# A change to a kernel

A Trainium2 kernel in Tile. Each change is traced through the code before it is run; then its result is given, and at the end why.

## The inputs

From the reference program:

~~~python
D_MODEL = 1024
BATCH = 1
SEQ = 256
DEPTH = 2
HEAD_DIM = 64
ATT_HEADS = D_MODEL // HEAD_DIM
ATT_WIDTH = ATT_HEADS * HEAD_DIM
ROT_DIM = HEAD_DIM // 4
ROPE_THETA = 500000.0
DILATED_PATTERNS = ((128, 1), (512, 4), (2048, 16))
MAX_REACH = 2048
Q_BLOCK = 128
SSM_WIDTH = D_MODEL // 2
SSM_GROUP = 16
SSM_GROUPS = SSM_WIDTH // SSM_GROUP
SSM_STATE = 64
POOL_WIDTH = 2 * D_MODEL
POOL_WINDOWS = (2, 4, 8, 16)
POOL_GROUP = POOL_WIDTH // len(POOL_WINDOWS)
EVEN_IN = 4 * ATT_WIDTH + 2 * SSM_WIDTH
EVEN_OUT = ATT_WIDTH + SSM_WIDTH
ODD_IN = 2 * POOL_WIDTH
N_EVEN = (DEPTH + 1) // 2
N_ODD = DEPTH // 2
RMS_EPS = 1e-6
RET_HEAD_DIM = 128
RET_WIDTH = D_MODEL // 2
RET_HEADS = RET_WIDTH // RET_HEAD_DIM
HGRN_HEAD_DIM = 128
HGRN_WIDTH = D_MODEL - RET_WIDTH
HGRN_HEADS = HGRN_WIDTH // HGRN_HEAD_DIM
MIX_WIDTH = RET_WIDTH + HGRN_WIDTH
IN_WIDTHS = [RET_WIDTH] * 4 + [HGRN_WIDTH] * 5
IN_COLS = sum(IN_WIDTHS)
RET_CHUNK = 128
HGRN_CHUNK = 64
ROPE_BASE = 10000.0
def setup_inputs(seed=0):
    out = dict(first_inputs(seed))
    for name, value in second_inputs(seed + 1).items():
        if name != "x":
            out[name + "_2"] = value
    return out
def setup_inputs(seed=0):
    import zlib
    import numpy as np
    out = dict(_drawn_inputs(seed))
    spreads = {}
    factors = {'ssm_a_re': 8.0,
     'ssm_glu_b': 5.917,
     'norm1_g_2': 2.822,
     'ret_norm_g_2': 6.363,
     'hgrn_norm_g_2': 6.573,
     'lower_bounds_2': 8.0,
     'norm2_g_2': 4.292,
     'final_norm_g_2': 2.832}
    for name, (base, spread) in spreads.items():
        noise = np.random.default_rng([zlib.crc32(name.encode()), seed]).standard_normal(out[name].shape)
        drawn = base * np.exp(spread * noise) if base else spread * noise
        out[name] = __import__('jax').numpy.asarray(drawn.astype(out[name].dtype))
    for name, factor in factors.items():
        out[name] = (out[name] * factor).astype(out[name].dtype)
    return out
~~~

## The kernel

This version passes the check below. Parts that the changes do not touch are left out, as marked.

~~~python
import math
from contextlib import ExitStack
import numpy as np
import concourse.bass as bass
import concourse.tile as tile
from concourse import mybir
from concourse._compat import with_exitstack
F32 = mybir.dt.float32
F32R = mybir.dt.float32r
BF16 = mybir.dt.bfloat16
I32 = mybir.dt.int32
U8 = mybir.dt.uint8
AF = mybir.ActivationFunctionType
OP = mybir.AluOpType
MAGIC = 12582912.0
EPS = 1e-6
D = 1024
T = 256
LEVELS = (1, 2, 4, 8, 16, 32, 64)
class Space:
    def __init__(self, *sizes):
        self.sizes = sizes
        self.log = []
        self.plan = None
        self.hook = None
        self.at = 0
    def event(self, *e):
        self.log.append(e)
    def take(self, n, region):
        k = self.at
        self.at += 1
        self.event("take", k, n, region)
        return k, (self.plan[0][k] if self.plan else 0)
    def give(self, k):
        self.event("give", k)
        if self.hook:
            self.hook()
    def place(self, order=(), size_of=None):
# ... lines 39 to 56 left out
        for r, size in enumerate(self.sizes):
            live, boxes = [], [(-1, -1, 0, 0)] + (gaps if r else [])
            for k, (t, n, reg) in take.items():
                if reg != r:
                    continue
                live = [x for x in live if x[2] > t]
                at = 0
                for a, b, _ in sorted(live):
                    if a - at >= n:
                        break
                    at = max(at, b)
                assert at + n <= size, ("no space", r, at + n)
                live.append((at, at + n, end.get(k, last)))
                addr[k] = at
                boxes.append((t, end.get(k, last), at, at + n))
            B.append(np.array(boxes, dtype=np.int64))
        waddr, when = {}, {}
        nxt = 0
        def room(r, n, t, d, grid):
            size = self.sizes[r]
            busy = sorted((x[2], x[3]) for x in B[r][(B[r][:, 0] < d) & (B[r][:, 1] > t)])
            spots = [size - n] + [a - n for a, _ in reversed(busy)]
            if grid:
                spots = list(range(size - n, -1, -BLOCK)) + (spots if grid == 1 else [])
            for a in spots:
                if 0 <= a <= size - n and not any(x < a + n and a < y for x, y in busy):
                    return a
            return None
        for t in range(last):
            while nxt < len(order):
                w = order[nxt]
                n, d = size_of(w), done[w]
                for r in range(len(self.sizes)):
                    spot = room(r, n, t, d, GRID.get(w[0], 0))
                    if spot is not None:
                        break
                else:
                    assert used[w] > t, ("weight does not fit", w)
                    break
                waddr[w] = (r, spot)
                when.setdefault(t, []).append(w)
                B[r] = np.vstack([B[r], [[t, d, spot, spot + n]]])
                nxt += 1
        return addr, waddr, when
class Buf:
    def __init__(self, space, region, ap, shape, dt):
        self.space, self.base = space, ap
        self.n = int(np.prod(shape))
        self.k, self.a = space.take(self.n, region)
        self.set(shape, dt)
    def set(self, shape, dt):
        self.ap = view(self.base[:, self.a:self.a + self.n], shape, dt)
    def __getitem__(self, k):
        return self.ap[k]
    def free(self):
        self.space.give(self.k)
def view(ap, shape, dt):
    if dt is not F32 and dt is not F32R:
        ap = ap.bitcast(dt)
    if len(shape) > 1:
        names = "abcdefg"[:len(shape)]
        ap = ap.rearrange("p (%s) -> p %s" % (" ".join(names), " ".join(names)),
                          **{k: s for k, s in zip(names[1:], shape[1:])})
    return ap
TUNE = dict(ssm=0.8, h0=0.55, h1=1.0, pr=0, pl=0, hg=2.0, rs=0.3, ro=1.0, pre=3)
KM = 2
BLOCK = 2048
GRID = dict(w_gate_2=2, w_up_2=2, w_down_2=2, w_out_2=2, even_w_in=1, even_w_out=1, odd_w_in=1, odd_w_out=1, w_in_2=1)
SLAB = 32 * 1024
RSLAB = 14 * 1024 + 512
@with_exitstack
def tile_net(ctx, tc, A, out, phases, space, rspace):
    nc = tc.nc
    const = ctx.enter_context(tc.tile_pool(name="const", bufs=1))
    rpool = ctx.enter_context(tc.tile_pool(name="rpool", bufs=1))
    small = ctx.enter_context(tc.tile_pool(name="small", bufs=4))
    psum = ctx.enter_context(tc.tile_pool(name="psum", bufs=4, space=bass.MemoryType.PSUM))
    slab = const.tile([128, SLAB], F32, name="slab")
    second = [None, 0]
    ring = []
    def second_is(dt):
        if dt is F32R and second[1] is not dt:
            second[:] = [rpool.tile([128, RSLAB], F32R, tag="second", name="rslab"), dt]
            ring[:] = [[Buf(rspace, 0, second[0], [512], F32R) for _ in range(4)] for _ in range(2)]
        elif dt is F32:
            for b in sum(ring, []):
                b.free()
            second[:] = [rpool.tile([128, RSLAB], F32, tag="second", name="mslab"), dt]
            space.event("open")
            pump()
    def act(shape, dt=F32):
        if dt is F32R:
            return Buf(rspace, 0, second[0], shape, dt)
        if second[1] is F32:
            return Buf(space, 1, second[0], shape, dt)
        return Buf(space, 0, slab, shape, dt)
    def mm():
        return psum.tile([128, 512], F32, tag="mm", name="mm", bufs=4)
    def ax():
        return psum.tile([128, 512], F32, tag="ax", name="ax", bufs=4)
    held = []
    def work(shape, dt=F32):
        b = act(shape, dt)
        held.append(b)
        return b.ap
    W = {}
    def w_src(item):
        name, idx, lay, r0, r1, c0, c1 = item
        a = A[name]
        if lay == "pack":
            return a
        for k in idx:
            a = a[k]
        if lay == "pk":
            return a.rearrange("(p k) f -> p k f", p=128)[:, r0:r1, c0:c1]
        if lay == "kp":
            return a.rearrange("(k p) f -> p k f", p=128)[:, r0:r1, c0:c1]
        return a.rearrange("g (k p) f -> p g k f", p=128)[:, r0:r1]
    def pump():
        if space.plan is None:
            return
        _, waddr, when = space.plan
        for t in sorted(when):
            if t >= len(space.log):
                break
            for item in when.pop(t):
                src = w_src(item)
                shape = list(src.shape[1:])
                n = int(np.prod(shape))
                r, a = waddr[item]
                W[item] = view((second[0] if r else slab)[:, a:a + n], shape, F32)
                nc.sync.dma_start(W[item], src)
    space.hook = pump
    def weight(item):
        space.event("use", item)
        if space.plan is None:
            src = w_src(item)
            shape = list(src.shape[1:])
            return view(slab[:, 0:int(np.prod(shape))], shape, F32)
        pump()
        return W[item]
    def done(item):
        space.event("done", item)
        pump()
    def pack(name, w=None):
        w = weight(pack_item(name)) if w is None else w
        r, at = {}, 0
        for nm, shape in PACKS[name][0]:
            n = int(np.prod(shape))
            r[nm] = view(w[:, at:at + n], list(shape), F32)
            at += n
        return r
    bg = []
    def strand(g, rate):
        bg.append([g, rate, 0.0])
    def tick():
        for b in list(bg):
            b[2] += b[1]
            while b[2] >= 1.0:
                b[2] -= 1.0
                try:
                    next(b[0])
                except StopIteration:
                    bg.remove(b)
                    break
    def drain(*gs):
        while bg:
            tick()
        for g in gs:
            for _ in g:
                pass
    cnt = [0]
    pre = []
    def presplit(ph):
        if ph not in phases:
            return
        item = FIRST[ph]
        w = weight(halves(item)[0])
        for j in range(TUNE["pre"]):
            pre.append(split_(w[:, j, :]))
    def split(w):
        if pre:
            return pre.pop(0)
        if TUNE["pr"]:
            with tc.high_priority(TUNE["pr"]):
                return split_(w)
        return split_(w)
    def split_(w):
        n = w.shape[-1]
        hi, lo = (r[cnt[0] % 4].ap for r in ring)
        nc.scalar.activation(hi, w, AF.Copy)
        cnt[0] += 1
        e = nc.gpsimd if TUNE["pl"] and cnt[0] % TUNE["pl"] == 0 else nc.vector
        e.tensor_tensor(lo, w, hi, op=OP.subtract)
        return hi, lo
    def proj_tok(w, ks, xs, ps, first, last):
        for j, k in enumerate(ks):
            hi, lo = split(w[:, j, :])
            for i in range(2):
                s = slice(i * 128, i * 128 + 128)
                st, sp = first and j == 0, last and j == len(ks) - 1
                nc.tensor.matmul(ps[i], lhsT=xs[0][:, k, s], rhs=hi, start=st, stop=False)
                nc.tensor.matmul(ps[i], lhsT=xs[1][:, k, s], rhs=hi, start=False, stop=False)
                nc.tensor.matmul(ps[i], lhsT=xs[0][:, k, s], rhs=lo, start=False, stop=sp)
            tick()
    def proj_T(w, ks, xs, ps, first=True, last=True):
        for j, k in enumerate(ks):
            hi, lo = split(w[:, j, :])
            for c in range(4):
                o = ps[c // 2].rearrange("p (a t) -> p a t", a=2)[:, c % 2, :]
                s = slice(c * 128, c * 128 + 128)
                st = first and j == 0 and c % 2 == 0
                sp = last and j == len(ks) - 1
                nc.tensor.matmul(o, lhsT=hi[:, s], rhs=xs[0][:, k, :], start=st, stop=False, skip_group_check=True)
                nc.tensor.matmul(o, lhsT=hi[:, s], rhs=xs[1][:, k, :], start=False, stop=False, skip_group_check=True)
                nc.tensor.matmul(o, lhsT=lo[:, s], rhs=xs[0][:, k, :], start=False, stop=sp, skip_group_check=True)
            tick()
    def halves(item):
        name, idx, lay, r0, r1, c0, c1 = item
        m = (r0 + r1) // 2
        return [(name, idx, lay, r0, m, c0, c1), (name, idx, lay, m, r1, c0, c1)]
    def dense_tok(item, xs):
        ps = [mm(), mm()]
        for n, h in enumerate(halves(item)):
            proj_tok(weight(h), range(h[3], h[4]), xs, ps, n == 0, n == 1)
            done(h)
        return ps
    def dense_T(item, xs, ps):
        for n, h in enumerate(halves(item)):
            proj_T(weight(h), range(h[3], h[4]), xs, ps, n == 0, n == 1)
            done(h)
        return ps
    def dense_rows(item, xs, k0, ps, first, last):
        two = halves(item)
        w = [weight(h) for h in two]
        def part(n, j, hf):
            proj_tok(w[n][:, j:j + 1, hf * 512:hf * 512 + 512], [k0 + 2 * n + j], xs, [ps[0][hf], ps[1][hf]],
                     first and n == 0 and j == 0, last and n == 1 and j == 1)
        if last:
            for m in range(8):
                part(m // 2 % 2, m % 2, m // 4)
            for h in two:
                done(h)
        else:
            for m in range(8):
                part(m // 4, m // 2 % 2, m % 2)
                if m % 4 == 3:
                    done(two[m // 4])
    def sink(n):
        return small.tile([128, n], BF16, tag="sink", name="sink", bufs=1)
    def rstd_from(ss, n, width):
        v = small.tile([128, n], F32, tag=f"rv{n}", name="rv")
        nc.vector.tensor_scalar(v, ss, 1.0 / width, EPS, op0=OP.mult, op1=OP.add)
        r = small.tile([128, n], F32, tag=f"rr{n}", name="rr")
        nc.gpsimd.tensor_tensor(r, v, mhalf[:, 0:1].to_broadcast([128, n]), op=OP.pow)
        return r
    stats = []
    def rstd_of(ss):
        v = small.tile([128, 2], F32, tag="rv2", name="rv")
        nc.vector.scalar_tensor_tensor(v, ss[:, 0:2], EPS, ss[:, 2:4], op0=OP.add, op1=OP.add)
        r = small.tile([128, 2], F32, tag="rr2", name="rr")
        nc.gpsimd.tensor_tensor(r, v, mhalf[:, 0:1].to_broadcast([128, 2]), op=OP.pow)
        return r
    def square(acc, d, dve=False):
        if dve:
            nc.vector.scalar_tensor_tensor(sink(512), d, 1.0 / D, d, op0=OP.mult, op1=OP.mult, accum_out=acc)
        else:
            nc.scalar.activation(sink(512), d, AF.Square, scale=1.0 / 32, accum_out=acc)
    def x_piece(i, h, dve=False):
        if not stats:
            stats.append(small.tile([128, 4], F32, tag="xss", name="xss"))
        square(stats[0][:, 2 * h + i:2 * h + i + 1], xr[:, i, 512 * h:512 * h + 512], dve)
    def x_stats():
        if not stats:
            for h in range(2):
                for i in range(2):
                    x_piece(i, h, i == 1)
        return rstd_of(stats.pop())
    def x_add(i, h, y):
        s = slice(512 * h, 512 * h + 512)
        nc.vector.tensor_tensor(xr[:, i, s], xr[:, i, s], y, op=OP.add)
        x_piece(i, h)
    def diag(r):
        dg = [small.tile([128, 128], F32, tag="diag", name="diag", bufs=2) for _ in range(2)]
        for i in range(2):
            nc.vector.tensor_scalar(dg[i], ident, r[:, i:i + 1], None, op0=OP.mult)
        return dg
    def turned(gain, dg):
        hi = act([8, 256], F32R)
        lo = act([8, 256], F32R)
        for g in range(4):
            p = ax().rearrange("p (a t) -> p a t", a=2)
            for a in range(2):
                k = 2 * g + a
                for i in range(2):
                    nc.tensor.matmul(p[:, a, i * 128:i * 128 + 128], lhsT=xr[:, i, 128 * k:128 * k + 128], rhs=dg[i],
                                     start=True, stop=True, skip_group_check=True)
            for a in range(2):
                k = 2 * g + a
                nc.scalar.activation(hi[:, k, :], p[:, a, :], AF.Copy, scale=gain[:, k:k + 1])
                nc.vector.scalar_tensor_tensor(lo[:, k, :], p[:, a, :], gain[:, k:k + 1], hi[:, k, :],
                                               op0=OP.mult, op1=OP.subtract)
        return hi, lo
    def norm_T(gain):
        return turned(gain, diag(x_stats()))
    def raw_T(gain):
        xs = turned(gain, (ident, ident))
        return xs, x_stats()
    def silu2(outp, ps, shape):
        b = act([512])
        t = b.ap
        tv = t if len(shape) == 1 else t.rearrange("p (a b) -> p a b", a=shape[0])
        nc.scalar.activation(tv, ps, AF.Tanh, scale=0.5)
        nc.vector.scalar_tensor_tensor(outp, tv, 1.0, ps, op0=OP.add, op1=OP.mult)
        b.free()
    def post_add(ps, row):
        ss = small.tile([128, 4], F32, tag="yss", name="yss")
        t = work([4, 512])
        for h in range(2):
            for i in range(2):
# ... lines 377 to 381 left out
        for h in range(2):
            for i in range(2):
                s = slice(512 * h, 512 * h + 512)
                nc.vector.scalar_tensor_tensor(xr[:, i, s], t[:, 2 * h + i], r[:, i:i + 1], xr[:, i, s],
                                               op0=OP.mult, op1=OP.add)
                x_piece(i, h)
    xr = const.tile([128, 2, D], F32, name="xr")
    nc.sync.dma_start(xr, A["x"][0].rearrange("(i p) d -> p i d", p=128))
    ident = const.tile([128, 128], F32, name="ident")
    nc.gpsimd.dma_start(ident, A["ident"])
    gtile = const.tile([128, PACKS["pG"][1]], F32, name="gtile")
    gains = pack("pG", gtile)
    ones = const.tile([128, 128], F32, name="ones")
    nc.gpsimd.memset(ones, 1.0)
    mhalf = const.tile([128, 1], F32, name="mhalf")
    nc.vector.memset(mhalf, -0.5)
    def phase_A():
        V, G, S = nc.vector, nc.gpsimd, nc.scalar
# ... lines 400 to 405 left out
        def s16():
            return work([16])
        def vexp(x):
            y, n, r, u, o = s16(), s16(), s16(), s16(), s16()
# ... lines 410 to 424 left out
        V.tensor_tensor(th, aim, dt, op=OP.mult)
        V.tensor_scalar(n, th, 1.0 / (2 * math.pi), MAGIC, op0=OP.mult, op1=OP.add)
        V.tensor_scalar(n, n, MAGIC, None, op0=OP.subtract)
# ... lines 428 to 433 left out
        phi, ph, pl = s16(), s16(), s16()
# ... lines 435 to 437 left out
        V.tensor_scalar(ph, phi, big, big, op0=OP.add, op1=OP.subtract)
        V.tensor_tensor(pl, phi, ph, op=OP.subtract)
        V.tensor_tensor(t0, are, dt, op=OP.mult)
        rho = vexp(t0)
        def sincos(so, co, f, tmp):
            S.activation(so, f, AF.Sin, scale=6.2831845)
            S.activation(tmp, f, AF.Abs)
            S.activation(co, tmp, AF.Sin, scale=-6.2831845, bias=hpi[:, 0:1])
        hpi = work([1])
        V.memset(hpi, math.pi / 2)
        def chunk(col):
            return ("even_w_in", (0,), "kp", 0, 8, col, col + 512)
# ... lines 450 to 456 left out
            def table1(ct):
                f0, f1 = act([4, 256]), act([4, 256])
                for jj in range(4):
                    S.activation(f0[:, jj], trow, AF.Copy, scale=ph[:, 4 * ct + jj:4 * ct + jj + 1])
                V.tensor_scalar(f1.ap, f0.ap, MAGIC, MAGIC, op0=OP.add, op1=OP.subtract)
                f0v, f1v = (x.ap.rearrange("p a t -> p (a t)") for x in (f0, f1))
                G.tensor_tensor(f0v, f0v, f1v, op=OP.subtract)
                G.tensor_tensor(f1.ap, trow[:, None, :].to_broadcast([128, 4, 256]),
                                pl[:, 4 * ct:4 * ct + 4, None].to_broadcast([128, 4, 256]), op=OP.mult)
                G.tensor_tensor(f0v, f0v, f1v, op=OP.add)
                tab[ct] = (f0, f1)
            def table2(ct):
                f0, f1 = tab[ct]
                f0v, f1v = (x.ap.rearrange("p a t -> p (a t)") for x in (f0, f1))
                V.tensor_scalar(f1.ap, f0.ap, MAGIC, MAGIC, op0=OP.add, op1=OP.subtract)
                G.tensor_tensor(f0v, f0v, f1v, op=OP.subtract)
            def table3(ct):
                f0, f1 = tab[ct]
                sn, cs = act([4, 256]), act([4, 256])
                sincos(sn.ap, cs.ap, f0.ap, f1.ap)
                f0.free()
                f1.free()
                bp = act([2, 4, 128])
                for m, b in enumerate((b_re, b_im)):
                    G.tensor_tensor(bp[:, m].rearrange("p j (h n) -> p (j h) n", h=2),
                                    b[:, ct, :][:, None, :].to_broadcast([128, 8, 64]),
                                    bmask[:, :, None].to_broadcast([128, 8, 64]), op=OP.mult)
                tab[ct] = (sn, cs, bp)
            def rot(ct, jj):
                sn, cs, _ = tab[ct]
                return (x[:, jj][:, None, :].to_broadcast([128, 2, 256]) for x in (cs, sn))
            def enter(ct, jj):
                pb = ax().rearrange("p (a t) -> p a t", a=2)
                for m in range(2):
                    nc.tensor.matmul(pb[:, m, :], lhsT=tab[ct][2][:, m, jj], rhs=uT[:, ct, :], start=True, stop=True,
                                     skip_group_check=True)
                cb, sb = rot(ct, jj)
                ra, rb = act([2, 256]), act([2, 256])
                V.tensor_tensor(ra.ap, pb, cb, op=OP.mult)
                V.tensor_tensor(rb.ap, pb, sb, op=OP.mult)
                G.tensor_tensor(ra[:, 0], ra[:, 0], rb[:, 1], op=OP.add)
                G.tensor_tensor(ra[:, 1], ra[:, 1], rb[:, 0], op=OP.subtract)
                pend[ct, jj] = (ra, rb)
# ... lines 500 to 619 left out
        def qk_chunk(c, isq, dst):
            col = (0 if isq else 1024) + 512 * c
            ps = dense_tok(chunk(col), xs)
            for i in range(2):
# ... lines 624 to 629 left out
                t = [small.tile([128, 8, 8], F32, tag=f"rp{m}", name=f"rp{m}", bufs=2) for m in range(4)]
# ... lines 631 to 641 left out
        def v_chunk(c, dst):
            col = 2048 + 512 * c
            ps = dense_tok(chunk(col), xs)
            for i in range(2):
                S.activation(dst[:, i], ps[i], AF.Copy, scale=0.5)
        def gT_chunk(col, dst):
            ps = dense_T(chunk(col), xs, [mm(), mm()])
            for a in range(2):
                silu2(dst[:, 2 * a:2 * a + 2, :], ps[a].rearrange("p (a t) -> p a t", a=2), [2])
        def heads(qT, kT, vt, sgT, mo):
            nb = k2["nbias"]
            sc, tr = {}, {}
            def scores(ct, hh):
# ... lines 655 to 657 left out
                st = small.tile([128, 6], F32, tag="hst", name="hst")
# ... lines 659 to 674 left out
            def turn(ct, hh):
                pt = ax()
                s = sc.pop((ct, hh))
                for m in range(3):
                    nc.tensor.transpose(pt[:, 128 * m:128 * m + 128], s[:, 128 * m:128 * m + 128], ident)
                s.free()
                s = act([384])
                S.activation(s.ap, pt[:, 0:384], AF.Copy)
                tr[ct, hh] = s
# ... lines 684 to 712 left out
        def group(c, rest):
            qT, kT = act([4, 256]), act([4, 256])
            qk_chunk(c, True, qT)
            qk_chunk(c, False, kT)
            vt = act([2, 512])
            v_chunk(c, vt)
            sgT = act([4, 256])
            gT_chunk(3072 + 512 * c, sgT)
            mo = (act([4, 256], F32R), act([4, 256], F32R))
            return heads(qT, kT, vt, sgT, mo), mo
# ... lines 723 to 745 left out
    def phase_B():
        V = nc.vector
# ... lines 748 to 753 left out
        def axs():
            return [ax(), ax()]
# ... lines 756 to 774 left out
        def out_mm(g, z):
            item = ("odd_w_out", (0,), "kp", 4 * g, 4 * g + 4, 0, 1024)
            dense_rows(item, z, 0, yp, g == 0, g == 3)
            z[0].free()
            z[1].free()
# ... lines 780 to 822 left out
    def phase_C(L):
        V, G = nc.vector, nc.gpsimd
# ... lines 825 to 829 left out
        rh = small.tile([128, 2], F32, tag="rh", name="rh")
        V.tensor_scalar(rh, rx, 0.5, None, op0=OP.mult)
        rhv = small.tile([128, 2], F32, tag="rhv", name="rhv")
# ... lines 833 to 846 left out
        def chunk(n):
            return ("w_in_2", (L,), "kp", 0, 8, 512 * n, 512 * n + 512)
        def tok(n):
            return dense_tok(chunk(n), xs)
        lfh, lfl, kTT = [], [], []
        for d, n in enumerate((5, 6)):
# ... lines 853 to 856 left out
            for i in range(2):
                nc.scalar.activation(kk[:, i], ps[i], AF.Tanh, scale=rh[:, i:i + 1])
                if L == 0:
                    nc.scalar.activation(e[:, i], ps[i], AF.Abs, scale=rx[:, i:i + 1])
                    V.tensor_scalar(z[:, i], ps[i], rx[:, i:i + 1], 0.0, op0=OP.mult, op1=OP.min)
                else:
                    V.tensor_scalar(e[:, i], ps[i], rx[:, i:i + 1], -44.0, op0=OP.mult, op1=OP.max)
            nc.scalar.activation(e.ap, e.ap, AF.Exp, scale=-1.0)
# ... lines 865 to 868 left out
            V.tensor_tensor(z.ap, z.ap, e.ap, op=OP.subtract)
            nc.scalar.activation(lh.ap, z.ap, AF.Copy)
            V.tensor_tensor(ll.ap, z.ap, lh.ap, op=OP.subtract)
            V.tensor_scalar(kk.ap, kk.ap, -0.5, 0.5, op0=OP.mult, op1=OP.add)
            if L:
                V.tensor_tensor(kk.ap, kk.ap, lb[:, None, :].to_broadcast([128, 2, 512]), op=OP.mult)
            for i in range(2):
                p = ax().rearrange("p (c t) -> p c t", c=4)
                for m in range(4):
                    nc.tensor.transpose(p[:, m, :], kk[:, i, m * 128:m * 128 + 128], ident)
                nc.scalar.activation(kt[:, :, i * 128:i * 128 + 128], p, AF.Copy)
            z.free()
            kk.free()
# ... lines 882 to 888 left out
        qTT = act([4, 256])
        ps = dense_T(chunk(4), xs, [mm(), mm()])
        pr = ax()
        dg = diag(rx)
        for i in range(2):
            nc.tensor.matmul(pr[:, 128 * i:128 * i + 128], lhsT=ones, rhs=dg[i], start=True, stop=True,
                             skip_group_check=True)
        rrow = act([256])
        nc.scalar.activation(rrow.ap, pr[:, 0:256], AF.Copy)
        for a in range(2):
            q = act([2, 256])
# ... lines 900 to 909 left out
        PT = [act([4, 256]) for _ in range(2)]
# ... lines 911 to 914 left out
        def hgrn():
            for i in range(2):
                zs = []
                for hp in range(2):
                    E = []
                    for m in range(4):
                        e = act([2, 512])
                        for hh in range(2):
                            h = 2 * hp + hh
                            lh, ll = (lfh[0], lfl[0]) if m < 2 else (lfh[1], lfl[1])
                            p = ax()
                            s = slice(h * 128, h * 128 + 128)
                            nc.tensor.matmul(p, lhsT=lh[:, i, s], rhs=mf[:, m, 64 * i:64 * i + 512], start=True, stop=False)
                            nc.tensor.matmul(p, lhsT=ll[:, i, s], rhs=mf[:, m, 64 * i:64 * i + 512], start=False, stop=True)
# ... lines 929 to 931 left out
                    zk, zq = act([2, 7, 128]), act([2, 7, 128])
                    hs = slice(2 * hp, 2 * hp + 2)
                    ts = slice(i * 128, i * 128 + 128)
                    for m, (src, dst, half) in enumerate(((kTT[0], zk, 0), (qTT, zq, 1), (kTT[1], zk, 1), (qTT, zq, 0))):
                        for l, B in enumerate(LEVELS):
# ... lines 937 to 940 left out
                        yield
                    zf, zb = (zk128, zq128) if i == 0 else (zq128, zk128)
                    sf, sb = (kTT[0], qTT) if i == 0 else (qTT, kTT[1])
                    for m in range(2):
                        tq = slice(i * 128 + 64 * m, i * 128 + 64 * m + 64)
                        G.tensor_tensor(zf[:, hs, tq], E[m][:, :, 448 * i:448 * i + 64], sf[:, hs, tq], op=OP.mult)
                        G.tensor_tensor(zb[:, hs, tq], E[2 + m][:, :, 448 * i:448 * i + 64], sb[:, hs, tq], op=OP.mult)
# ... lines 948 to 954 left out
                    for hh in range(2):
                        nc.tensor.matmul(p[:, 128 * hh:128 * hh + 128], lhsT=kd[:, hh], rhs=qTT[:, 2 * hp + hh, ts],
                                         start=True, stop=True, skip_group_check=True)
                    dst = PT[i][:, hs, ts]
                    nc.scalar.activation(dst, p[:, 0:256].rearrange("p (h t) -> p h t", h=2), AF.Copy)
                    kd.free()
                    for l in range(7):
                        p = ax()
                        for hh in range(2):
                            nc.tensor.matmul(p[:, 128 * hh:128 * hh + 128], lhsT=zk[:, hh, l], rhs=zq[:, hh, l],
                                             start=True, stop=True, skip_group_check=True)
                        V.copy_predicated(dst, mk.bitcast(I32)[:, l, :][:, None, :].to_broadcast([128, 2, 128]),
                                          p[:, 0:256].rearrange("p (h t) -> p h t", h=2))
# ... lines 968 to 974 left out
            for j in range(2):
                p = ax()
                for h in range(4):
                    o = 1 - j
                    nc.tensor.matmul(p[:, 128 * h:128 * h + 128], lhsT=zk128[:, h, j * 128:j * 128 + 128],
                                     rhs=zq128[:, h, o * 128:o * 128 + 128], start=True, stop=True,
                                     skip_group_check=True)
                nc.scalar.activation(PT[j][:, :, o * 128:o * 128 + 128], p.rearrange("p (h t) -> p h t", h=4), AF.Copy)
            yield
        def hgrn_out():
            for i in range(2):
                p = ax()
                for h in range(4):
                    s = slice(h * 128, h * 128 + 128)
                    for j in range(2):
                        nc.tensor.matmul(p[:, s], lhsT=PT[j][:, h, i * 128:i * 128 + 128], rhs=hv[:, j, s],
                                         start=(j == 0), stop=(j == 1), skip_group_check=True)
                ss = small.tile([128, 1], F32, tag="hss", name="hss")
                nc.scalar.activation(sink(512), p, AF.Square, accum_out=ss)
# ... lines 994 to 1000 left out
        def to_mix(a, i, c0, g):
# ... lines 1002 to 1004 left out
            p = ax().rearrange("p (c t) -> p c t", c=4)
            ts = slice(i * 128, i * 128 + 128)
            for m in range(4):
                nc.tensor.transpose(p[:, m, :], a[:, m * 128:m * 128 + 128], ident)
            b = act([4, 128])
            V.scalar_tensor_tensor(b.ap, p, 0.5, g[:, :, None].to_broadcast([128, 4, 128]), op0=OP.mult, op1=OP.mult)
            nc.scalar.activation(mxh[:, c0:c0 + 4, ts], b.ap, AF.Copy)
            V.tensor_tensor(mxl[:, c0:c0 + 4, ts], b.ap, mxh[:, c0:c0 + 4, ts], op=OP.subtract)
            b.free()
        def silu_tok(n, dst):
            ps = tok(n)
            for i in range(2):
                t = act([512])
                nc.scalar.activation(t.ap, ps[i], AF.Tanh, scale=rh[:, i:i + 1])
                V.scalar_tensor_tensor(dst[:, i], t.ap, 1.0, ps[i], op0=OP.add, op1=OP.mult)
                t.free()
        strand(hgrn(), TUNE["hg"])
        pvs = tok(7)
        for i in range(2):
            nc.scalar.activation(hv[:, i], pvs[i], AF.Copy, scale=rhv[:, i:i + 1])
        def rope(n):
            ps = tok(n)
            xT = act([4, 256])
            for i in range(2):
                a, b = act([512]), act([512])
                t, t2 = act([4, 64]), act([4, 64])
                nc.scalar.activation(a.ap, ps[i], AF.Copy, scale=rx[:, i:i + 1])
                av = a.ap.rearrange("p (h c d) -> p h c d", c=2, d=64)
                bv = b.ap.rearrange("p (h c d) -> p h c d", c=2, d=64)
# ... lines 1034 to 1042 left out
                for m in range(4):
                    nc.tensor.transpose(p[:, m, :], b[:, m * 128:m * 128 + 128], ident)
                nc.scalar.activation(xT[:, :, i * 128:i * 128 + 128], p, AF.Copy)
                for x in (t, t2, a, b):
                    x.free()
# ... lines 1048 to 1052 left out
        RP = []
        dec = pack(f"pD{L}")["decay"]
        def ret_scores():
            RP.extend(act([4, 256]) for _ in range(2))
            for h in range(4):
                p = ax().rearrange("p (j t) -> p j t", j=2)
                for j in range(2):
                    nc.tensor.matmul(p[:, j, :], lhsT=rT[1][:, h, j * 128:j * 128 + 128], rhs=rT[0][:, h, :],
                                     start=True, stop=True, skip_group_check=True)
                for j in range(2):
                    V.tensor_tensor(RP[j][:, h, :], p[:, j, :], dec[:, h, j, :], op=OP.mult)
# ... lines 1064 to 1067 left out
        def ret_out():
            for i in range(2):
                p = ax()
                for h in range(4):
                    s = slice(h * 128, h * 128 + 128)
                    for j in range(2):
                        nc.tensor.matmul(p[:, s], lhsT=RP[j][:, h, i * 128:i * 128 + 128], rhs=rv[:, j, s],
                                         start=(j == 0), stop=(j == 1), skip_group_check=True)
                ss = small.tile([128, 4], F32, tag="ss4", name="ss4")
                a = act([4, 128])
# ... lines 1078 to 1094 left out
        for i in range(2):
            nc.scalar.activation(rv[:, i], ps[i], AF.Copy, scale=rx[:, i:i + 1])
        strand(ret_out(), TUNE["ro"])
        silu_tok(8, sgh)
        xs[0].free()
        xs[1].free()
        drain(hgrn_out())
        for b in PT + RP + [hv, zk128, zq128, sgh, sgr, rv]:
            b.free()
        pump()
        ps = [[mm(), mm()], [mm(), mm()]]
        for k in range(2):
            item = ("w_out_2", (L,), "kp", 4 * k, 4 * k + 4, 0, 1024)
            dense_rows(item, mix, 4 * k, ps, k == 0, k == 1)
        mix[0].free()
        mix[1].free()
        for h in range(2):
            for i in range(2):
                x_add(i, h, ps[i][h])
    def phase_M(L):
        V, G = nc.vector, nc.gpsimd
        second_is(F32)
        gain, wr = gains[f"norm2_g{L}"], gains[f"w_router{L}"]
        i32, tri = gains["iota32"], gains["tri"]
        V.tensor_tensor(wr, wr, gains[f"norm2_r{L}"][:, :, None].to_broadcast([128, 8, 32]), op=OP.mult)
        xT = act([8, 256])
        pl = ax()
        def logits(k):
            c = slice(32 * (k % 4), 32 * (k % 4) + 32)
            nc.tensor.matmul(pl[c, 0:256], lhsT=wr[:, k, :], rhs=xT[:, k, :], start=(k < 4), stop=(k > 3),
                             skip_group_check=True)
        for g in range(4):
            p = mm().rearrange("p (a t) -> p a t", a=2)
            for a in range(2):
                for i in range(2):
                    k = 2 * g + a
                    nc.tensor.transpose(p[:, a, i * 128:i * 128 + 128], xr[:, i, 128 * k:128 * k + 128], ident)
            if g < 3:
                nc.scalar.activation(xT[:, 2 * g:2 * g + 2, :], p, AF.Copy)
            else:
                V.tensor_copy(xT[:, 2 * g:2 * g + 2, :], p)
            if g == 2:
                for k in range(4):
                    logits(k)
        for k in range(4, 8):
            logits(k)
        r = x_stats()
        xT.free()
        lg = work([256])
        V.tensor_copy(lg, pl[:, 0:256])
        pt = ax()
        for i in range(2):
            nc.tensor.matmul(pt[:, 16 * i:16 * i + 16], lhsT=lg[:, 128 * i:128 * i + 128], rhs=gains["join"],
                             start=True, stop=True, skip_group_check=True)
        ptv = pt[:, 0:32].rearrange("p (i e) -> p i e", i=2)
        mx = small.tile([128, 2], F32, tag="mx", name="mx")
        V.tensor_reduce(mx, ptv, axis=mybir.AxisListType.X, op=OP.max)
        V.scalar_tensor_tensor(mx, mx, -1.0, r, op0=OP.mult, op1=OP.mult)
        af = small.tile([128, 2, 16], F32, tag="af", name="af", bufs=1)
        sm = small.tile([128, 2], F32, tag="sm", name="sm")
        for i in range(2):
            nc.scalar.activation(af[:, i], ptv[:, i], AF.Exp, scale=r[:, i:i + 1], bias=mx[:, i:i + 1],
                                 accum_out=sm[:, i:i + 1])
        V.reciprocal(sm, sm)
        V.tensor_tensor(af, af, sm[:, :, None].to_broadcast([128, 2, 16]), op=OP.mult)
        pa = ax()
        for i in range(2):
            nc.tensor.transpose(pa[0:16, 128 * i:128 * i + 128], af[:, i], ident)
        at = work([256])[0:16]
        V.tensor_copy(at, pa[0:16, 0:256])
        wk = work([256])[0:16]
        src = at
        for k in range(4):
            m8 = small.tile([16, 8], F32, tag="m8", name="m8")
            V.max(out=m8, in_=src)
            V.match_replace(out=wk, in_to_replace=m8, in_values=src, imm_value=-1.0)
            src = wk
        pp = ax()
        for i in range(2):
            nc.tensor.transpose(pp[:, 16 * i:16 * i + 16], wk[:, 128 * i:128 * i + 128], ident[0:16, 0:16])
        sel = small.tile([128, 2, 16], F32, tag="sel", name="sel", bufs=1)
        V.tensor_scalar(sel, pp[:, 0:32].rearrange("p (i e) -> p i e", i=2), 0.0, None, op0=OP.is_lt)
        pc = ax()
        nc.tensor.matmul(pc[:, 0:32], lhsT=tri, rhs=sel.rearrange("p i e -> p (i e)"), start=True, stop=False,
                         skip_group_check=True)
        nc.tensor.matmul(pc[:, 16:32], lhsT=ones, rhs=sel[:, 0], start=False, stop=True, skip_group_check=True)
        pos = small.tile([128, 2, 16], F32, tag="pos", name="pos", bufs=1)
        V.tensor_tensor(pos, pc[:, 0:32].rearrange("p (i e) -> p i e", i=2), sel, op=OP.mult)
        xe = act([8, 512])
        def gather(gr, e0, e1, ks):
            n, m = 32 * (e1 - e0), len(ks)
            p = ax()
            for j, k in enumerate(ks):
                for i in range(2):
                    nc.tensor.matmul(p[:, n * j:n * j + n], lhsT=xr[:, i, k::8], rhs=gr[:, i, :],
                                     start=(i == 0), stop=(i == 1), skip_group_check=True)
            d = xe[:, ks[0]:ks[0] + m, 32 * e0:32 * e1]
            if m == 1 and ks[0] % 2:
                nc.scalar.activation(d[:, 0], p[:, 0:n], AF.Copy, scale=gain[:, ks[0]:ks[0] + 1])
            else:
                V.tensor_tensor(d, p[:, 0:n * m].rearrange("p (k c) -> p k c", k=m),
                                gain[:, ks[0]:ks[0] + m, None].to_broadcast([128, m, n]), op=OP.mult)
        g0 = act([2, 4, 32])
        V.tensor_tensor(g0.ap, pos[:, :, 0:4, None].to_broadcast([128, 2, 4, 32]),
                        i32[:, None, None, :].to_broadcast([128, 2, 4, 32]), op=OP.is_equal)
        V.tensor_tensor(g0.ap, g0.ap, r[:, :, None, None].to_broadcast([128, 2, 4, 32]), op=OP.mult)
        g0v = g0.ap.rearrange("p i e c -> p i (e c)")
        gather(g0v, 0, 4, range(0, 2))
        gather(g0v, 0, 4, range(2, 4))
        ohs = act([2, 16, 32])
        gr = act([2, 16, 32])
        af5 = small.tile([128, 2, 16], F32, tag="af5", name="af5", bufs=1)
        V.tensor_scalar(af5, af, 0.5, None, op0=OP.mult)
        for i in range(2):
            V.tensor_tensor(ohs[:, i], pos[:, i, :, None].to_broadcast([128, 16, 32]),
                            i32[:, None, :].to_broadcast([128, 16, 32]), op=OP.is_equal)
            G.tensor_tensor(gr[:, i], ohs[:, i], r[:, i:i + 1, None].to_broadcast([128, 16, 32]), op=OP.mult)
            G.tensor_tensor(ohs[:, i], ohs[:, i], af5[:, i, :, None].to_broadcast([128, 16, 32]), op=OP.mult)
        grv = gr.ap.rearrange("p i e c -> p i (e c)")
        yb = act([1024])
        G.memset(yb.ap, 0.0)
        y = None
        for e in range(16):
            es = slice(32 * e, 32 * e + 32)
            pgu = []
            for nm in ("w_gate_2", "w_up_2"):
                p = ax()
                for k0 in range(0, 8, KM):
                    if e == 0 and nm == "w_gate_2" and k0 < 4:
                        gather(g0v, 0, 4, range(k0 + 4, k0 + 6))
                    item = (nm, (L, e), "pk", k0, k0 + KM, 0, 1024)
                    w = weight(item)
                    for k in range(KM):
                        for c in range(4):
                            kk = k0 + k
                            nc.tensor.matmul(p[32 * c:32 * c + 32, 0:256], lhsT=xe[:, kk, es],
                                             rhs=w[:, k, 256 * c:256 * c + 256], start=(kk == 0), stop=(kk == 7),
                                             skip_group_check=True)
                    done(item)
                pgu.append(p)
            if e == 0:
                g0.free()
            if e == 2:
                for k in range(8):
                    gather(grv[:, :, 128:512], 4, 16, [k])
                gr.free()
            t, h = act([256]), act([256])
            nc.scalar.activation(t.ap, pgu[0][:, 0:256], AF.Tanh, scale=0.5)
            V.scalar_tensor_tensor(t.ap, t.ap, 1.0, pgu[0][:, 0:256], op0=OP.add, op1=OP.mult)
            V.tensor_tensor(h.ap, t.ap, pgu[1][:, 0:256], op=OP.mult)
            p = ax()
            for a in range(2):
                nc.tensor.transpose(p[:, 128 * a:128 * a + 128], h[:, 128 * a:128 * a + 128], ident)
            hT = act([2, 128])
            V.tensor_copy(hT.ap, p[:, 0:256].rearrange("p (a t) -> p a t", a=2))
            t.free()
            h.free()
            p = ax()
            for k0 in range(0, 8, KM):
                item = ("w_down_2", (L, e), "kp", k0, k0 + KM, 0, 1024)
                w = weight(item)
                for k in range(KM):
                    kf = k0 + k
                    cc, a = kf // 2, kf % 2
                    for c in range(4):
                        nc.tensor.matmul(p[32 * c:32 * c + 32, 0:256], lhsT=hT[:, a, 32 * cc:32 * cc + 32],
                                         rhs=w[:, k, 256 * c:256 * c + 256], start=(kf == 0), stop=(kf == 7),
                                         skip_group_check=True)
                done(item)
            hT.free()
            b = yb
            for c in range(4):
                q = slice(32 * c, 32 * c + 32)
                if c % 2:
                    nc.scalar.activation(b[q, 256 * c:256 * c + 256], p[q, 0:256], AF.Copy)
                else:
                    V.tensor_copy(b[q, 256 * c:256 * c + 256], p[q, 0:256])
            p = ax()
            for i in range(2):
                for c in range(4):
                    nc.tensor.matmul(p[32 * c:32 * c + 32, 128 * i:128 * i + 128], lhsT=ohs[:, i, e, :], rhs=ident,
                                     start=True, stop=True, skip_group_check=True)
            sT = act([256])
            nc.scalar.activation(sT.ap, p[:, 0:256], AF.Copy)
            if y is None:
                y = [[mm(), mm()], [mm(), mm()]]
            for i in range(2):
                for hf in range(2):
                    nc.tensor.matmul(y[i][hf], lhsT=sT[:, 128 * i:128 * i + 128], rhs=b[:, 512 * hf:512 * hf + 512],
                                     start=(e == 0), stop=(e == 15))
            sT.free()
        for hf in range(2):
            for i in range(2):
                x_add(i, hf, y[i][hf])
        for b in [yb, xe, ohs] + held:
            b.free()
        held[:] = []
        space.event("close")
    for ph in phases:
        pump()
        if ph == ("B" if "B" in phases else phases[0]):
            nc.scalar.dma_start(gtile, A["pG"])
        for b in held:
            b.free()
        held[:] = []
        if ph[0] in "ABC":
            second_is(F32R)
        if ph == "A":
            phase_A()
        elif ph == "B":
            phase_B()
        elif ph[0] == "C":
            phase_C(int(ph[1]))
        elif ph[0] == "M":
            phase_M(int(ph[1]))
        elif ph == "F":
            frow = pack("pF")["final_norm_g"]
            r = x_stats()
            for i in range(2):
                nc.vector.scalar_tensor_tensor(xr[:, i], xr[:, i], r[:, i:i + 1], frow, op0=OP.mult, op1=OP.mult)
                nc.sync.dma_start(out[0, i * 128:i * 128 + 128, :], xr[:, i])
            done(pack_item("pF"))
    if phases[-1] != "F":
        nc.sync.dma_start(out[0].rearrange("(i p) d -> p i d", p=128), xr)
def pack_item(name):
    return (name, (), "pack", 0, 0, 0, 0)
def _packs():
    p = {}
    p["pA"] = [("pre_norm0", (8,)), ("ssm_a_re", (16,)), ("ssm_a_im", (16,)), ("ssm_log_dt", (16,)), ("trow", (256,)),
               ("ssm_b_re", (4, 64)), ("ssm_b_im", (4, 64)), ("ssm_c_re", (16, 16)), ("ssm_c_im", (16, 16)),
               ("bmask", (8,)), ("ssm_d", (4,)), ("ssm_glu_b", (4,)), ("ropc", (2, 8)), ("rops", (2, 8))]
    p["pA2"] = [("nbias", (384,)), ("post_norm0", (1024,))]
    p["pB"] = [("pre_norm1", (8,)), ("pool_scale", (16,)), ("icnt", (4, 16)), ("post_norm1", (1024,))]
    for L in range(2):
        p[f"pE{L}"] = [("hmat", (4, 576))] + ([("lower0", (512,)), ("lower1", (512,))] if L else [])
        p[f"pH{L}"] = [("hmask", (7, 128))]
        p[f"pR{L}"] = [("rotc", (2, 64)), ("rots", (2, 64))]
        p[f"pD{L}"] = [("decay", (4, 2, 256))]
    p["pG"] = [("iota32", (32,)), ("tri", (128,)), ("join", (16,))]
    for L in range(2):
        p["pG"] += [(f"norm1_g{L}", (8,)), (f"ret_norm_g{L}", (4,)), (f"hgrn_norm_g{L}", (4,)),
                    (f"norm2_g{L}", (8,)), (f"norm2_r{L}", (8,)), (f"w_router{L}", (8, 32))]
    p["pF"] = [("final_norm_g", (1024,))]
    return {k: (v, sum(int(np.prod(s)) for _, s in v)) for k, v in p.items()}
PACKS = _packs()
# ... lines 1340 to 1370 left out
def _split_items(p):
    for ph in "ABC":
        for k in [k for k in p if k[0] == ph]:
            r = []
            for w in p[k]:
                name, idx, lay, r0, r1, c0, c1 = w
                if lay in ("pk", "kp") and name != "ssm_glu_w":
                    m = (r0 + r1) // 2
                    r += [(name, idx, lay, r0, m, c0, c1), (name, idx, lay, m, r1, c0, c1)]
                else:
                    r.append(w)
            p[k] = r
    return p
PLAN = _split_items(_plan())
FIRST = {"B": ("odd_w_in", (0,), "kp", 0, 8, 0, 512)}
FIRST.update({f"C{L}": ("w_in_2", (L,), "kp", 0, 8, 2560, 3072) for L in range(2)})
PHASES = ("A", "B", "C0", "M0", "C1", "M1", "F")
def w_floats(item):
    name, idx, lay, r0, r1, c0, c1 = item
    if lay == "pack":
        return PACKS[name][1]
    return (r1 - r0) * (2048 if lay == "g" else c1 - c0)
def build(nc, aps, out, phases):
    import concourse.bacc as bacc
    space = Space(SLAB, RSLAB)
    nc0 = bacc.Bacc("TRN2", target_bir_lowering=False, num_devices=1)
    aps0 = {k: nc0.dram_tensor(a.tensor.name, a.shape, F32, kind="ExternalInput").ap() for k, a in aps.items()}
    out0 = nc0.dram_tensor("out0", out.shape, F32, kind="ExternalOutput").ap()
    tc0 = tile.TileContext(nc0)
    tc0.__enter__()
    rspace = Space(RSLAB)
    tile_net(tc0, aps0, out0, phases, space, rspace)
    order = [w for ph in phases for w in PLAN[ph]]
    real, rreal = Space(SLAB, RSLAB), Space(RSLAB)
    real.plan = space.place(order, w_floats)
    rreal.plan = rspace.place()
    with tile.TileContext(nc) as tc:
        tile_net(tc, aps, out, phases, real, rreal)
def _constants():
# ... lines 1410 to 1418 left out
    def tiles(a):
        return np.ascontiguousarray(a.reshape(2, 128, -1).transpose(1, 0, 2))
# ... lines 1421 to 1441 left out
    for l, B in enumerate(LEVELS):
# ... lines 1443 to 1445 left out
        mid2 = (second // B) * B
        cs = slice(64 * l + 64, 64 * l + 128)
        hm[0, :, cs] = (r > first[None]) & (r < mid1[None])
        hm[1, :, cs] = (r >= mid2[None]) & (r <= second[None])
        hm[2, :, cs] = (r >= mid2[None]) & (r < second[None])
        hm[3, :, cs] = (r >= first[None]) & (r < mid1[None])
        same = (s[:, None] // (2 * B)) == (s[None, :] // (2 * B))
# ... lines 1453 to 1462 left out
def joined(a, name):
    return np.concatenate([a[k].reshape(128, -1) for k, _ in PACKS[name][0]], axis=1)
def _layout(inputs):
    a = {k: np.ascontiguousarray(v) for k, v in inputs.items()}
    def states(v):
        return np.ascontiguousarray(v[0].reshape(16, 2, 64).transpose(1, 2, 0).reshape(128, 16))
# ... lines 1469 to 1475 left out
    def every(v):
        return np.broadcast_to(v.reshape(1, -1), (128, v.size))
# ... lines 1478 to 1501 left out
def kernel(**inputs):
# ... lines 1503 to 1507 left out
    for name, a in arrays.items():
        feed[f"in_{name}_dram"] = a
        aps[name] = nc.dram_tensor(f"in_{name}_dram", a.shape, mybir.dt.from_np(a.dtype), kind="ExternalInput").ap()
    out = nc.dram_tensor("out_0_dram", (1, T, D), F32, kind="ExternalOutput").ap()
# ... lines 1512 to 1515 left out
~~~

## The check

Each version is built for the chip and then run in the instruction-level simulator with its race detector on. The run must end, and the outputs must be finite and agree with the reference within bounds. A version can fail by a data race, a semaphore race, a deadlock, NaN or inf, wrong values, a read of memory that it has not written, or a refusal by the build. The simulator fills memory that was never written with NaN and refuses most reads of bytes that still belong to an earlier tile. Tile gives a tile its slot at its first write; tiles of one tag take their slots in the order in which the code first writes them, while other ready work may be reordered; a deadlock over slots is found when the kernel is built. The race detector takes semaphore waits and drains, with what follows from them, as order. Queue order serves between TensorE's matmuls and transposes, except in the row-tile case below; on another engine it does not order a compute instruction's write after an earlier compute instruction's read, whatever the distance. It also counts as data races, when nothing orders them, two engines on one PSUM bank and 32-partition quadrant, reads included; two matmuls from different row tiles of one tiling mode into one bank and quadrant; and two Pool instructions in which different Q7 cores both read or both write the same 16 partitions, the cores being counted from each operand's start partition. A wait on an engine's compute instruction covers its earlier compute instructions. Most reads of SBUF or PSUM bytes last written under another tensor's name are refused, padding included.

## Change 1, to the kernel above

~~~diff
--- before.py
+++ after.py
@@ -122,7 +122,7 @@
 KM = 2
 BLOCK = 2048
 GRID = dict(w_gate_2=2, w_up_2=2, w_down_2=2, w_out_2=2, even_w_in=1, even_w_out=1, odd_w_in=1, odd_w_out=1, w_in_2=1)
-SLAB = 32 * 1024
+SLAB = 31 * 1024
 RSLAB = 14 * 1024 + 512
 @with_exitstack
 def tile_net(ctx, tc, A, out, phases, space, rspace):
@@ -1140,12 +1140,13 @@
             logits(k)
         r = x_stats()
         xT.free()
-        lg = work([256])
-        V.tensor_copy(lg, pl[:, 0:256])
+        lg = act([256])
+        V.tensor_copy(lg.ap, pl[:, 0:256])
         pt = ax()
         for i in range(2):
             nc.tensor.matmul(pt[:, 16 * i:16 * i + 16], lhsT=lg[:, 128 * i:128 * i + 128], rhs=gains["join"],
                              start=True, stop=True, skip_group_check=True)
+        lg.free()
         ptv = pt[:, 0:32].rearrange("p (i e) -> p i e", i=2)
         mx = small.tile([128, 2], F32, tag="mx", name="mx")
         V.tensor_reduce(mx, ptv, axis=mybir.AxisListType.X, op=OP.max)
@@ -1160,9 +1161,9 @@
         pa = ax()
         for i in range(2):
             nc.tensor.transpose(pa[0:16, 128 * i:128 * i + 128], af[:, i], ident)
-        at = work([256])[0:16]
+        bufs = [act([256]) for _ in range(2)]
+        at, wk = (b[0:16] for b in bufs)
         V.tensor_copy(at, pa[0:16, 0:256])
-        wk = work([256])[0:16]
         src = at
         for k in range(4):
             m8 = small.tile([16, 8], F32, tag="m8", name="m8")
@@ -1172,6 +1173,8 @@
         pp = ax()
         for i in range(2):
             nc.tensor.transpose(pp[:, 16 * i:16 * i + 16], wk[:, 128 * i:128 * i + 128], ident[0:16, 0:16])
+        for b in bufs:
+            b.free()
         sel = small.tile([128, 2, 16], F32, tag="sel", name="sel", bufs=1)
         V.tensor_scalar(sel, pp[:, 0:32].rearrange("p (i e) -> p i e", i=2), 0.0, None, op0=OP.is_lt)
         pc = ax()
@@ -1211,8 +1214,6 @@
             G.tensor_tensor(gr[:, i], ohs[:, i], r[:, i:i + 1, None].to_broadcast([128, 16, 32]), op=OP.mult)
             G.tensor_tensor(ohs[:, i], ohs[:, i], af5[:, i, :, None].to_broadcast([128, 16, 32]), op=OP.mult)
         grv = gr.ap.rearrange("p i e c -> p i (e c)")
-        yb = act([1024])
-        G.memset(yb.ap, 0.0)
         y = None
         for e in range(16):
             es = slice(32 * e, 32 * e + 32)
@@ -1262,13 +1263,8 @@
                                          skip_group_check=True)
                 done(item)
             hT.free()
-            b = yb
-            for c in range(4):
-                q = slice(32 * c, 32 * c + 32)
-                if c % 2:
-                    nc.scalar.activation(b[q, 256 * c:256 * c + 256], p[q, 0:256], AF.Copy)
-                else:
-                    V.tensor_copy(b[q, 256 * c:256 * c + 256], p[q, 0:256])
+            yv = act([256])
+            V.tensor_copy(yv.ap, p[:, 0:256])
             p = ax()
             for i in range(2):
                 for c in range(4):
@@ -1277,18 +1273,22 @@
             sT = act([256])
             nc.scalar.activation(sT.ap, p[:, 0:256], AF.Copy)
             if y is None:
-                y = [[mm(), mm()], [mm(), mm()]]
-            for i in range(2):
-                for hf in range(2):
-                    nc.tensor.matmul(y[i][hf], lhsT=sT[:, 128 * i:128 * i + 128], rhs=b[:, 512 * hf:512 * hf + 512],
-                                     start=(e == 0), stop=(e == 15))
+                y = [mm() for _ in range(4)]
+            for c in range(4):
+                q = slice(32 * c, 32 * c + 32)
+                for i in range(2):
+                    nc.tensor.matmul(y[c][:, 256 * i:256 * i + 256], lhsT=sT[q, 128 * i:128 * i + 128], rhs=yv[q, :],
+                                     start=(e == 0 and i == 0), stop=(e == 15), skip_group_check=True)
+            yv.free()
             sT.free()
-        for hf in range(2):
-            for i in range(2):
-                x_add(i, hf, y[i][hf])
-        for b in [yb, xe, ohs] + held:
+        for c in range(4):
+            d = xr[:, :, 256 * c:256 * c + 256]
+            V.tensor_tensor(d, d, y[c].rearrange("p (i d) -> p i d", i=2), op=OP.add)
+            if c % 2:
+                for i in range(2):
+                    x_piece(i, c // 2)
+        for b in [xe, ohs]:
             b.free()
-        held[:] = []
         space.event("close")
     for ph in phases:
         pump()
~~~

### Trace

1. The hunks, in the diff's order.
   - `SLAB` goes from 32768 to 31744 floats per partition, which is 4096 bytes less in region 0.
   - `lg` becomes an `act` buffer, freed after the two `join` matmuls.
   - `at` and `wk` come from `bufs` and are freed after the `pp` transposes.
   - `yb` (1024 floats) and its Pool memset go.
   - The four block copies out of `p`, split between ACT and DVE, become one DVE copy into `yv` [128, 256].
   - `y` becomes four `mm` banks indexed by `c`. Eight K=32 matmuls replace four K=128 ones.
   - The tail adds per `c`, with `x_piece` on odd `c`. The final free list drops `yb` and `held`.

2. Does anything still expect the old types? `Buf.__getitem__` forwards to `ap`, so `lg[:, 128*i:...]` is legal, and `V.tensor_copy(lg.ap, ...)` passes an AP. `b[0:16]` gives 16-partition APs, and `at` and `wk` are used as such. The comprehension keeps its own `b`. The printed body of `phase_M` has no other `work` call, and `held` is emptied at the top of the phase loop. Nothing in it needs freeing at the end.

3. Are the early frees safe? `free` only logs a give and runs `pump`. Addresses lie inside the single tile `second[0]`, whose accesses Tile tracks. A later writer of `lg`'s bytes, a weight DMA included, is traced after the PE reads and gets a wait on them. The same holds for `wk`, read last by the i=1 transpose, and for `at`, read by DVE `max` and `match_replace` before it. The dry run and the real run trace the same calls, so the `take` numbers agree.

4. Region 1 in phase M: `xe` 4096, `ohs` 1024 and `gr` 1024 stay. `yb` takes away 1024, and `yv` adds 256 only between the hT free and the end of the expert. The three 256-float buffers no longer live through the phase. Live demand falls.

5. Region 0 loses 1024 floats. What about the grids? For a GRID 2 weight of n=2048, `range(size - n, -1, -BLOCK)` gives 29696, 27648, ..., 1024. That is 15 slots where there were 16. One expert uses 4+4+4=12 such items, each marked done after its use, and `phase_M` takes its activations from region 1. The M phases fit. `w_out_2` is used after `PT`, `RP`, `hv`, `zk128` and the rest are freed, so it has grid slots by its use. Phases A, B and C hold activations in region 0 and place 2048-float halves beside them. Does the peak there fit 31744? Parts of `place`, `_plan`, `heads` and `hgrn` are left out, so this total cannot be formed. `assert used[w] > t` fires only if a weight finds no room by its use. The risk remains open as an unproven build refusal.

6. `yv` copy: one PSUM input and one SBUF output, F32, on DVE, which is legal. The w_down matmuls write `p[32c:32c+32, 0:256]` for c=0..3, so all 128 partitions of columns 0..255 are written. Each column tile starts at kf=0 in its own quadrant, so no start clears another's bits. The bytes copied have all been written.

7. Is the new contraction the same sum? Old: `b` was block diagonal, with row 32c+s holding the down result in columns 256c..256c+255. `sT` row 32c+s holds `ohs[token, i, e, s]`, repeated for the four c. New, c=0: `sT[0:32, 128i:...]` against `yv[0:32]` gives columns 0..255. c=2 uses rows 64..95 and gives columns 512..767. c=3 uses rows 96..127 and gives 768..1023. Only zero products are dropped. The memset becomes unnecessary because no zero block is read.

8. Operand legality: lhsT and rhs both start at partition 32c with 32 rows, and the output starts at partition 0 with 128 rows. The Trainium skill's TensorE page allows row tiles at 0/32/64/96 that match the operands' start partitions. N=256 F32 at byte 1024·i lies in one 2 KiB bank.

9. Do the flags destroy a sum? e=0, i=0 has start true: it clears the bits of the whole bank on four quadrants and writes columns 0..255. e=0, i=1 has start false: the bits on columns 256..511 are clear, so it overwrites, which is the skill's PSUM idiom for two groups on disjoint columns. e=7: both halves have bits set and add. e=15: both add with stop set. No later start touches the bank, and old NaN in it is overwritten.

10. Do row tiles collide? Queue order does not serve across row tiles. At each e, `y[0]` is written only by row tile 0, up to `y[3]` only by row tile 3, and two live tiles never share a bank. Successive writes to one bank come from the same row tile, so queue order serves. With c outer and i inner, each pair also stays in one tile. A bank's earlier use is a phase M transpose tile `p = mm()`, read by ACT or DVE, and the new tile's first write waits on that release. Had the banks been indexed by i and hf, two row tiles would have met in one bank. Here they do not.

11. PSUM slots: four `mm` tiles stay live over the experts with `bufs=4`, as many as the old `y`. The loop body asks for no other `mm`; its scratch is `ax`. The four g tiles are all read before. No slot cycle forms.

12. `sT` and `yv` reuse: `yv` is written by DVE, `sT` by ACT, and PE waits on both. The next writer of those bytes waits on the last PE reader. MATMULs complete in program order by the skill's TensorE page, and the check says that a wait covers earlier instructions, so all four row tiles are covered.

13. Tail: `d` is [128, 2, 256] of `xr`, and `y[c]` viewed as [128, 2, 256] has i outer, as it was written. DVE has one PSUM input. After c=1, columns 0..511 are complete and `x_piece(0,0)`, `x_piece(1,0)` run; after c=3, h=1. The columns 2h+i = 0, 1, 2, 3 of `xss` are all written before `rstd_of`. The ACT squares read halves already added, and the c=2 add touches other columns. `stats` was emptied by the earlier `x_stats()`, so a fresh tile is used. `gather` read `xr` before the adds; Tile orders that PE-to-DVE pair.

14. Weighing: no certain fault was found. The riskiest new access is the K=32 matmul into `y[c]` from row tile c; `y[c][:, 256 * i:256 * i + 256]`, with one bank per row tile, closes it. What remains is the smaller `SLAB` in the phases whose placement is only partly printed, which would show as a build refusal. The forecast is a pass.

Verdict before the run: it passes the check (chance of passing: 82 in 100).

### Result

The version passed the check.

## Why change 1 passed

A near version failed with a data race:

~~~text
PsumBankConflict: PSUM bank conflict (core 0): PE WRITE(mm_5549) and the earlier PE WRITE(mm_5549) both use PSUM bank 6, partitions 0-31, and nothing orders them: the earlier instruction is PE instruction #3200 and engine PE is only synchronized with PE instructions through #3196. PSUM collision: two Tensor Engine matmuls from different row tiles (stationary operands at SBUF partitions 0 and 32, tiling mode 32x128) write the same PSUM bank quadrant (partitions 0-127 and 0-127) without ordering. The PE array runs different row tiles of one tiling mode concurrently; on trn2 this is NRT error 1004 (PSUM_COLLISION) at 4 or more fp32 columns per matmul and silently wrong sums at 1-2 columns.
[cut]
~~~

From that version to this one:

~~~diff
--- before.py
+++ after.py
@@ -123,6 +123,6 @@
 BLOCK = 2048
 GRID = dict(w_gate_2=2, w_up_2=2, w_down_2=2, w_out_2=2, even_w_in=1, even_w_out=1, odd_w_in=1, odd_w_out=1, w_in_2=1)
-SLAB = 32 * 1024
-RSLAB = 15 * 1024 + 256
+SLAB = 31 * 1024
+RSLAB = 14 * 1024 + 512
 @with_exitstack
 def tile_net(ctx, tc, A, out, phases, space, rspace):
@@ -1274,17 +1274,18 @@
             nc.scalar.activation(sT.ap, p[:, 0:256], AF.Copy)
             if y is None:
-                y = [[mm(), mm()], [mm(), mm()]]
-            for hf in range(2):
+                y = [mm() for _ in range(4)]
+            for c in range(4):
+                q = slice(32 * c, 32 * c + 32)
                 for i in range(2):
-                    for a in range(2):
-                        q = slice(64 * hf + 32 * a, 64 * hf + 32 * a + 32)
-                        nc.tensor.matmul(y[i][hf][:, 256 * a:256 * a + 256], lhsT=sT[q, 128 * i:128 * i + 128],
-                                         rhs=yv[q, :], start=(e == 0 and a == 0), stop=(e == 15),
-                                         skip_group_check=True)
+                    nc.tensor.matmul(y[c][:, 256 * i:256 * i + 256], lhsT=sT[q, 128 * i:128 * i + 128], rhs=yv[q, :],
+                                     start=(e == 0 and i == 0), stop=(e == 15), skip_group_check=True)
             yv.free()
             sT.free()
-        for hf in range(2):
-            for i in range(2):
-                x_add(i, hf, y[i][hf])
+        for c in range(4):
+            d = xr[:, :, 256 * c:256 * c + 256]
+            V.tensor_tensor(d, d, y[c].rearrange("p (i d) -> p i d", i=2), op=OP.add)
+            if c % 2:
+                for i in range(2):
+                    x_piece(i, c // 2)
         for b in [xe, ohs]:
             b.free()
~~~

The easiest break is the change from K=128 to K=32. `lhsT=sT[q, 128 * i:128 * i + 128]` with `q = slice(32 * c, 32 * c + 32)` puts each `c` in its own row tile, and every product covers output partitions 0-127. The rule is in the Trainium skill's PSUM page, in the check and in the message: different row tiles of one tiling mode may not write one bank and quadrant at the same time, and queue order does not separate them. The line that keeps it right is `y = [mm() for _ in range(4)]` with output `y[c][...]`. Bank `c` receives row tile `c` only, so its writes, i=0 and i=1 at every expert, are ordered by the queue.

The near version wrote `y[i][hf][:, 256 * a:256 * a + 256]` from rows `64 * hf + 32 * a`. For hf=0, a=0 and a=1 start at partitions 0 and 32 and share one bank. Disjoint columns do not help. The message names partitions 0 and 32, tiling mode 32x128 and bank 6, with PE synchronized only through #3196 before #3200. The pair is likely the a=0 and a=1 writes of hf=0.

The accumulation also holds: `start=(e == 0 and i == 0)` clears the bank once, i=1 then overwrites clear columns, and later experts add.

The trace in hindsight. The forecast was right. Step 10 decided it: one bank per row tile. It also named the indexing by `i` and `hf` that the near version ran and failed with. Step 9 closed the flags, and step 13 the regrouped adds and the order of the `xss` columns. Recounted: 29696 down to 1024 by 2048 is 15 slots, against 16 before, and 12 items per expert fit; the `yb` and `yv` sizes are 1024 and 256 floats. Step 5 rested on left-out `place`, `_plan`, `heads` and `hgrn`, and its doubt about the smaller `SLAB` is settled by the pass: the build found room. That the chip computes these sums correctly was not run.

To carry over. When a full K=128 matmul is cut into K=32 pieces at partitions 0, 32, 64 and 96, list for each PSUM bank the row tiles that write it. More than one unordered row tile of one tiling mode in a bank and quadrant is a collision, even at disjoint columns.
